# A change to a kernel

A Trainium2 kernel in raw Bass. Each change is traced through the code before it is run; then its result is given, and at the end why.

## The inputs

From the reference program:

~~~python
D_MODEL = 1024
BATCH = 1
SEQ = 256
DEPTH = 1
DEC_BATCH = 1
DEC_SEQ = 2048
PAST_LEN = 512
GRID_W = 64
N_HEADS = 8
QK_NOPE = 64
QK_ROPE = 32
V_HEAD = 64
Q_LORA = 256
KV_LORA = 128
ATTN_W = N_HEADS * V_HEAD
FNET_GROUPS = 8
FNET_CH = 64
FNET_W = FNET_GROUPS * FNET_CH
MIX_W = ATTN_W + FNET_W
IN_W = Q_LORA + KV_LORA + QK_ROPE + FNET_W
N_EXPERTS = 16
CAP_FACTOR = 2
D_EXPERT = 512
ROPE_BASE = 10000.0
EPS = 1e-6
Q_BLOCK = 128
kernel_name = 'hybrid_mla_fnet_ecmoe_diffusion_step'
_drawn_inputs = setup_inputs
def setup_inputs(seed: int = 0) -> dict:
    key = jax.random.key(seed)
    ks = jax.random.split(key, 32)
    f32 = jnp.float32
    def nrm(k, shape, scale):
        return jax.random.normal(k, shape, f32) * scale
    def gain(k, shape):
        return 1.0 + 0.02 * jax.random.normal(k, shape, f32)
    L = DEPTH
    return {
        'x_prompt': nrm(ks[0], (BATCH, SEQ, D_MODEL), 1.0),
        'x_sample': nrm(ks[1], (DEC_BATCH, DEC_SEQ, D_MODEL), 1.0),
        'cache_ckv': nrm(ks[2], (DEC_BATCH, DEPTH, PAST_LEN, KV_LORA), 1.0),
        'cache_kpe': nrm(ks[3], (DEC_BATCH, DEPTH, PAST_LEN, QK_ROPE), 1.0),
        'c': nrm(ks[4], (DEC_BATCH, D_MODEL), 1.0),
        'c_ctx': nrm(ks[5], (D_MODEL,), 1.0),
        'w_mod': nrm(ks[6], (L, D_MODEL, 6 * D_MODEL), 0.5 * D_MODEL ** -0.5),
        'b_mod': nrm(ks[7], (L, 6 * D_MODEL), 0.02),
        'norm1_g': gain(ks[8], (L, D_MODEL)),
        'w_in': nrm(ks[9], (L, D_MODEL, IN_W), D_MODEL ** -0.5),
        'q_norm_g': gain(ks[10], (L, Q_LORA)),
        'w_uq': nrm(ks[11], (L, Q_LORA, N_HEADS * (QK_NOPE + QK_ROPE)), Q_LORA ** -0.5),
        'kv_norm_g': gain(ks[12], (L, KV_LORA)),
        'w_ukv': nrm(ks[13], (L, KV_LORA, N_HEADS * (QK_NOPE + V_HEAD)), KV_LORA ** -0.5),
        'w_fmix': nrm(ks[14], (L, FNET_GROUPS, FNET_CH, FNET_CH), FNET_CH ** -0.5),
        'w_out': nrm(ks[15], (L, MIX_W, D_MODEL), MIX_W ** -0.5),
        'norm2_g': gain(ks[16], (L, D_MODEL)),
        'w_router': nrm(ks[17], (L, D_MODEL, N_EXPERTS), D_MODEL ** -0.5),
        'w_e_gate': nrm(ks[18], (L, N_EXPERTS, D_MODEL, D_EXPERT), D_MODEL ** -0.5),
        'w_e_up': nrm(ks[19], (L, N_EXPERTS, D_MODEL, D_EXPERT), D_MODEL ** -0.5),
        'w_e_down': nrm(ks[20], (L, N_EXPERTS, D_EXPERT, D_MODEL), D_EXPERT ** -0.5),
        'final_g': gain(ks[21], (D_MODEL,)),
    }
def setup_inputs(seed=0):
    import zlib
    import numpy as np
    out = dict(_drawn_inputs(seed))
    spreads = {}
    factors = {'cache_ckv': 8.0,
     'cache_kpe': 8.0,
     'norm1_g': 3.114,
     'q_norm_g': 8.0,
     'kv_norm_g': 3.076,
     'norm2_g': 8.0,
     'final_g': 2.75}
    for name, (base, spread) in spreads.items():
        noise = np.random.default_rng([zlib.crc32(name.encode()), seed]).standard_normal(out[name].shape)
        drawn = base * np.exp(spread * noise) if base else spread * noise
        out[name] = __import__('jax').numpy.asarray(drawn.astype(out[name].dtype))
    for name, factor in factors.items():
        out[name] = (out[name] * factor).astype(out[name].dtype)
    return out
~~~

## The kernel

This version passes the check below. Parts that the changes do not touch are left out, as marked.

~~~python
import numpy as np
from contextlib import ExitStack
import concourse.bass as bass
from concourse import mybir
F32 = mybir.dt.float32
BF16 = mybir.dt.bfloat16
F32R = mybir.dt.float32r
U32 = mybir.dt.uint32
ACT = mybir.ActivationFunctionType
ALU = mybir.AluOpType
AX = mybir.AxisListType
P = 128
D = 1024
DK = D // P
CTX, LAT, PAST = 256, 2048, 512
CT, LT, KC = CTX // P, LAT // P, PAST // P
NT = CT + LT
NTOK = CTX + LAT
KEYS = PAST + LAT + CTX
H = 8
NOPE, ROPE, VH = 64, 32, 64
QK = NOPE + ROPE
QL, KVL = 256, 128
FW = 512
LATW = QL + KVL + ROPE
NE = 16
CAP_L, CAP_C = 2 * LAT // NE, 2 * CTX // NE
DE = 512
EPS = 1e-6
SCALE = float(QK) ** -0.5
ROWW = D + NE
def is_int(n):
    return isinstance(n, int)
def active(n, first, last):
    return not is_int(n) or first <= n <= last
def wait_slot(eng, sem, m, per, depth):
    if not is_int(m) or m >= depth:
        eng.wait_ge(sem, (m - depth + 1) * per)
class Chain:
    def __init__(self, eng, sem, per, m):
        self.eng, self.sem, self.base, self.n, self.per = eng, sem, m * per, 0, per
    def link(self, ins):
        self.n += 1
        assert self.n <= self.per
        ins.then_inc(self.sem, 1)
        self.eng.wait_ge(self.sem, self.base + self.n)
class PoolWaits:
    def __init__(self, pool, passed):
        self.pool, self.passed = pool, passed
    def wait_ge(self, sem, value):
        self.pool.wait_ge(sem, value)
        if not is_int(value):
            self.pool.sem_inc(self.passed, 1)
    def Fori(self, *args):
        return self.pool.Fori(*args)
def run_steps(eng, step, loop_from, loop_to, last):
    for n in range(2 * loop_from):
        step(n, n % 2, n // 2)
    with eng.Fori(loop_from, loop_to) as j:
        step(2 * j, 0, j)
        step(2 * j + 1, 1, j)
    for n in range(2 * loop_to, last + 1):
        step(n, n % 2, n // 2)
def at(v, m):
    if is_int(m):
        return v[:, m]
    names = "abcd"[:len(v.shape) - 2]
    return v[:, bass.ds(m, 1)].rearrange(f"p o {' '.join(names)} -> p (o {names[0]}) {' '.join(names[1:])}")
def split_hi(dve, hi, src):
    return dve.tensor_copy(hi, src)
def split_lo(eng, lo, src, hi):
    return eng.tensor_tensor(lo, src, hi.bitcast(F32), ALU.subtract)
def program(nc, a, upto=99):
    with ExitStack() as ctx:
        sb = lambda name, shape, dt=F32: ctx.enter_context(nc.sbuf_tensor(name, shape, dt))
        pers = {
            "ident": sb("ident", [P, P]),
            "mods": sb("mods", [P, 6 * DK, 2]),
            "gs1": sb("gs1", [P, DK, 2]),
            "gs2": sb("gs2", [P, DK, 2]),
            "neg_half": sb("neg_half", [P, 1]),
            "AFF": sb("aff", [P, NT, NE]),
            "IDX": sb("slot_row", [P, NE, 3], U32),
            "sems": [],
        }
        modulation(nc, a, pers)
        if upto < 1:
# ... lines 88 to 109 stand in the diff
        if upto < 5:
            return
        with ExitStack() as ex:
            raw = [ex.enter_context(nc.sbuf_tensor(f"w_piece{r}", [P, DK, P], F32)) for r in range(ExpertWeights.RING)]
            loaded = [ex.enter_context(nc.semaphore(f"w_piece_loaded{r}")) for r in range(ExpertWeights.RING)]
            pers["expert_weights"] = ExpertWeights(a, raw, loaded)
            routing(nc, a, pers)
            if upto < 6:
                return
            experts(nc, a, pers)
        final_norm(nc, a, pers)
def clear_semaphores(nc, sems):
    nums = [s.num for s in sems]
    assert nums == list(range(nums[0], nums[0] + len(nums)))
    with nc.Block() as block:
        @block.gpsimd
        def _(pool):
            pool.sem_clear(range(nums[0], nums[0] + len(nums)))
def modulation(nc, a, t):
    NB, BC, NS = 12, 512, 3
    QT = BC // P
    with ExitStack() as x:
        sb = lambda name, shape, dt=F32: x.enter_context(nc.sbuf_tensor(name, shape, dt))
        sem = lambda name: t["sems"].append(x.enter_context(nc.semaphore(name))) or t["sems"][-1]
# ... lines 134 to 140 left out
        w_loaded = [sem(f"mod_w_loaded{s}") for s in range(NS)]
# ... lines 142 to 145 left out
        mods, gs1, gs2, ident = t["mods"], t["gs1"], t["gs2"], t["ident"]
        w_v = a["w_mod"][0].rearrange("(k p) n -> p k n", p=P)
        block = x.enter_context(nc.Block())
        @block.sync
        def _(sp):
            def load(n, s, i):
                if not is_int(i) or i >= 1:
                    sp.wait_ge(block_done, n - NS + 1)
                sp.dma_start(wm[s][:], w_v[:, :, bass.ds(n * BC, BC)]).then_inc(w_loaded[s], 16)
# ... lines 155 to 160 left out
        def _(pe):
            pe.wait_ge(vec_loaded, 96)
            nc.tensor.transpose(v_ps[:, 0:NROW], vrow[:], ident[0:NROW, 0:NROW]).then_inc(vecT_done, 1)
            pe.wait_ge(silu_done, 1)
            def block_of(n, s, i):
                pe.wait_ge(w_loaded[s], 16 * (i + 1))
                if not is_int(i) or i >= 1:
# ... lines 168 to 182 left out
        def _(act):
            act.dma_start(ident[:], a["k_ident"]).then_inc(vec_loaded, 16)
# ... lines 185 to 195 left out
            act.dma_start(a["s_gates"].rearrange("g k (j p) -> (g k j) p", p=P), gate_row[:]).then_inc(gates_stored, 16)
            act.wait_ge(gates_stored, 16)
        @block.vector
        def _(dve):
# ... lines 200 to 204 left out
            def add_bias(n, s):
                dve.wait_ge(block_done, n + 1)
                bias = bcol[:, bass.ds(n * QT, QT)].unsqueeze(2).to_broadcast([P, QT, 2])
                nc.vector.tensor_tensor(mods[:, bass.ds(n * QT, QT), :],
                                        mp[s][:, 0:2 * QT].rearrange("p (q k) -> p q k", k=2), bias,
                                        ALU.add).then_inc(block_read, 1)
# ... lines 211 to 216 left out
            link = Chain(dve, chain, 4, 0).link
            for g, (gs, seg) in enumerate(((gs1, 1), (gs2, 4))):
# ... lines 219 to 221 left out
                for kind in range(2):
                    nc.vector.tensor_copy(gate_col[:, g, kind, :],
                                          mods[:, (2 + 3 * g) * DK:(3 + 3 * g) * DK, kind]).then_inc(gates_ready, 1)
            dve.wait_ge(gateT_done, 1)
            nc.vector.tensor_copy(gate_row[:], v_ps[0:4 * DK, 0:P]).then_inc(gateT_copied, 1)
def mixing_in(nc, a, t):
    with ExitStack() as x:
        sb = lambda name, shape, dt=F32: x.enter_context(nc.sbuf_tensor(name, shape, dt))
        sem = lambda name: t["sems"].append(x.enter_context(nc.semaphore(name))) or t["sems"][-1]
        ps = lambda name: x.enter_context(nc.psum_tensor(name, [P, 512], F32))
        two = range(2)
# ... lines 233 to 238 left out
        xt = [sb(f"x{s}", [P, D]) for s in two]
        xn = [sb(f"xn{s}", [P, D]) for s in two]
        junk, junk_p = sb("junk", [P, D]), sb("junk_p", [P, QL + KVL])
        ssx = [sb(f"ssx{s}", [P, 1]) for s in two]
        msx, rsx = sb("msx", [P, 1]), [sb(f"rsx{s}", [P, 1]) for s in two]
        hT = [sb(f"hT{s}", [P, DK, P]) for s in two]
# ... lines 245 to 254 left out
        xT_ps = [ps("xT_ps0"), ps("xT_ps1")]
# ... lines 256 to 258 left out
        w_loaded, rows_loaded, cache_loaded = sem("in_w_loaded"), sem("in_rows_loaded"), sem("in_cache_loaded")
        x_loaded = [sem(f"in_x_loaded{s}") for s in two]
        st_stored = [sem(f"in_state_stored{s}") for s in two]
        q_stored = [sem(f"in_q_stored{s}") for s in two]
        ssx_done, rsx_done, xn_done, xT_done = sem("in_ssx"), sem("in_rsx"), sem("in_xn"), sem("in_xT")
        hTa, hTv = sem("in_hT_act"), sem("in_hT_dve")
# ... lines 265 to 272 left out
        mods, gs1, F, ckvT, kpeT, ident = (t[k] for k in ("mods", "gs1", "F", "ckvT", "kpeT", "ident"))
# ... lines 274 to 281 left out
        def _(sp):
            def load_x(n, s):
                wait_slot(sp, xn_done, n, 1, 2)
                src = xp[n * P:(n + 1) * P, :] if is_int(n) and n < CT else xs[bass.ds((n - CT) * P, P), :]
                sp.dma_start(xt[s][:], src).then_inc(x_loaded[s], 16)
            for n in two:
                load_x(n, n)
            sp.dma_start(w_in[:, :, 0:LATW], a["w_in"][0].rearrange("(k p) n -> p k n", p=P)[:, :, 0:LATW])\
                .then_inc(w_loaded, 16)
            sp.dma_start(w_in[:, :, LATW:], a["w_in"][0].rearrange("(k p) n -> p k n", p=P)[:, :, LATW:])\
                .then_inc(w_loaded, 16)
            sp.dma_start(w_uq[:], a["w_uq"][0].rearrange("(k p) n -> p k n", p=P)).then_inc(w_loaded, 16)
# ... lines 294 to 318 left out
        def _(act):
# ... lines 320 to 329 left out
            def step(n, s, j):
# ... lines 331 to 336 left out
                if active(n, 1, NT):
# ... lines 338 to 347 left out
                    nc.scalar.activation(junk_p[:, QL:], pa[o][:, QL:QL + KVL], ACT.Square,
                                         accum_out=ssp[o][:, 1:2]).then_inc(ssp_done, 1)
# ... lines 350 to 354 left out
                if active(n, 0, NT - 1):
                    kind = 0 if is_int(n) and n < CT else 1
# ... lines 357 to 537 left out
def fourier(nc, a, t):
    with ExitStack() as x:
        sb = lambda name, shape, dt=F32: x.enter_context(nc.sbuf_tensor(name, shape, dt))
        sem = lambda name: x.enter_context(nc.semaphore(name))
        two = range(2)
        FT, HT, QT = FW // P, LT // 2, LT // 4
# ... lines 544 to 564 left out
        F, out = t["F"], t["fmixT"]
# ... lines 566 to 694 left out
        if "s_fmixd" in a:
            x.close()
            with nc.Block() as b2, nc.semaphore("dbg") as ds:
# ... lines 698 to 703 left out
        sb = lambda name, shape, dt=F32: x.enter_context(nc.sbuf_tensor(name, shape, dt))
        sem = lambda name: x.enter_context(nc.semaphore(name))
# ... lines 706 to 709 left out
        nm, prob = sb("c_neg_max", [P, H, CT]), sb("c_probT", [P, H, CT, CTX])
# ... lines 711 to 733 left out
                nc.tensor.matmul(bank[HP + n][:, 0:H * VH], t["ckvT"][:, K0 + n * P:K0 + (n + 1) * P],
                                 wt[:, :, NOPE:], start=True, stop=True).then_inc(v_done, 1)
# ... lines 736 to 819 left out
def attention(nc, a, t):
    with ExitStack() as x:
        sb = lambda name, shape, dt=F32: x.enter_context(nc.sbuf_tensor(name, shape, dt))
        sem = lambda name: x.enter_context(nc.semaphore(name))
        two = range(2)
        CH = 512
        KL = PAST + LAT
        NS, TG = KL // P, CH // P
        NC = KL // CH
# ... lines 829 to 850 left out
        mx, nm = sb("chunk_max", [P, TG, NC]), sb("neg_max", [P, TG])
# ... lines 852 to 857 left out
        kv_ps = x.enter_context(nc.psum_tensor("kv_ps", [P, CH], F32))
        OT_ps = x.enter_context(nc.psum_tensor("OT_ps", [P, CH], F32))
        w_loaded, q_loaded, constants = sem("a_w_loaded"), sem("a_q_loaded"), sem("a_constants")
# ... lines 861 to 884 left out
                nc.tensor.matmul(kv_ps[0:NOPE, :], w_h[:, 0:NOPE], t["ckvT"][:, u * CH:(u + 1) * CH],
                                 start=True, stop=True).then_inc(unit_done, 1)
# ... lines 887 to 889 left out
                    last = nc.tensor.matmul(kv_ps[:, i * VH:(i + 1) * VH], t["ckvT"][:, n * P:(n + 1) * P],
                                            w_h[:, NOPE:], start=True, stop=True)
                last.then_inc(unit_done, 1)
        def dve_unit(dve, u, par, heads):
            dve.wait_ge(unit_done, heads * UNITS + u + 1)
            if u < NC:
                ps, cols = kv_ps[0:NOPE, :], slice(u * CH, (u + 1) * CH)
# ... lines 897 to 928 left out
                last = nc.tensor.matmul(row_ps[0:1, i * P:(i + 1) * P], nm[:, i:i + 1], t["ident"][:],
                                        start=True, stop=True)
            last.then_inc(row_done, 1)
        def act_row(act, j, g):
            act.wait_ge(row_done, group_done(j, g))
            nc.scalar.copy(qhi[g % QRING][QK:QK + 1, :], row_ps[0:1, :]).then_inc(row_copied, 1)
        def dve_q(dve, j, g):
            dve.wait_ge(q_loaded, (j * G + (g + 1)) * 16)
            raw = q_raw[:].rearrange("p t q -> p (t q)")
            split_hi(nc.vector, qhi[g % QRING][0:QK, :], raw).then_inc(q_hi_done, 1)
            dve.wait_ge(q_hi_done, j * G + g + 1)
            split_lo(nc.vector, qlo[g % QRING][:], raw, qhi[g % QRING][0:QK, :]).then_inc(q_split, 1)
        @block.sync
        def _(sync):
            sp = PoolWaits(sync, sp_passed)
            def load_w(h):
                sync.dma_start(w_h[:], a["w_ukv"][0][:, bass.ds(h * (NOPE + VH), NOPE + VH)]).then_inc(w_loaded, 16)
# ... lines 946 to 963 left out
            sp.wait_ge(q_loaded, 16 * (G * H // 2 + 2))
            sp.wait_ge(w_loaded, 16 * (H + 1))
        @block.tensor
        def _(pe):
# ... lines 968 to 977 left out
            with pe.Fori(0, H // 2) as j:
                def scores(s):
# ... lines 980 to 985 left out
                    keys = slice(n * P, (n + 1) * P)
# ... lines 987 to 1031 left out
        def _(act):
# ... lines 1033 to 1036 left out
            with act.Fori(0, H // 2) as j:
                def out_copied(g):
                    act.wait_ge(pv_done, done(j, (g + 1) * NS - 1, S))
                    act.wait_ge(ot_done, group_done(j, g - 1))
                    nc.scalar.copy(OTs[:], O_ps[0:VH + 1, :]).then_inc(o_copied, 1)
                for s in range(S):
# ... lines 1043 to 1045 left out
                    nc.scalar.activation(prob[s % RING][:], S_ps[s % 2][:], ACT.Exp, scale=SCALE).then_inc(exp_done, 1)
# ... lines 1047 to 1052 left out
        def _(dve):
# ... lines 1054 to 1057 left out
            rope = t["kpeT"][NOPE:QK, 0:KL]
# ... lines 1059 to 1061 left out
            for s in two:
                split_hi(nc.vector, khi[s][NOPE:QK, :], rope).then_inc(constants, 1)
                nc.vector.tensor_copy(khi[s][QK:QK + 1, :], ones[QK:QK + 1, 0:1].broadcast_to([1, KL]))\
                    .then_inc(constants, 1)
                nc.vector.tensor_copy(vhi[s][:, :, VH], ones[:]).then_inc(constants, 1)
                nc.vector.tensor_copy(vlo[s][:, :, VH], zeros[:]).then_inc(constants, 1)
            dve.wait_ge(constants, 10)
            for s in two:
                split_lo(nc.vector, klo[s][NOPE:QK, :], rope, khi[s][NOPE:QK, :]).then_inc(constants, 1)
# ... lines 1071 to 1076 left out
            with dve.Fori(0, H // 2) as j:
                def out_scaled(g):
                    dve.wait_ge(ot_done, group_done(j, g))
                    OT = OT_ps[:, 0:TG * (VH + 1)].rearrange("p (t d) -> p t d", t=TG)
                    nc.vector.reciprocal(rinv[:], OT[:, :, VH]).then_inc(inv_done, 1)
                    dve.wait_ge(inv_done, j * G + g + 1)
                    n = CT + (g % GH) * TG
                    dst = t["O"][:, n:n + TG, bass.ds((j * 2 + g // GH) * VH, VH)]
                    nc.vector.tensor_tensor(dst, OT[:, :, 0:VH], rinv[:].unsqueeze(2).broadcast_to([P, TG, VH]), ALU.mult)\
                        .then_inc(o_done, 1)
                for s in range(S):
# ... lines 1088 to 1092 left out
                    split_hi(nc.vector, phi[s % RING][:], prob[s % RING][:]).then_inc(p_hi_done, 1)
# ... lines 1094 to 1096 left out
                        dve_q(dve, j, g + 2)
                    if n == O_STEP and g >= 1:
                        out_scaled(g - 1)
                out_scaled(G - 1)
        @block.gpsimd
        def _(pool):
            pool.sem_inc(p_lo_done, PRIMED)
            pool = PoolWaits(pool, passed)
            with pool.Fori(0, H // 2) as j:
                for s in range(S):
                    pool.wait_ge(pv_done, done(j, s - RING, S))
                    pool.wait_ge(p_hi_done, done(j, s, S))
                    split_lo(nc.gpsimd, plo[s % RING][:], prob[s % RING][:], phi[s % RING][:]).then_inc(p_lo_done, 1)
        if "s_attnd" in a:
            x.close()
            with nc.Block() as b2, nc.semaphore("dbg2") as ds:
                @b2.sync
                def _(sp):
                    sp.dma_start(a["s_attnd"], t["O"][:]).then_inc(ds, 16)
                    sp.wait_ge(ds, 16)
def mixing_out(nc, a, t):
    with ExitStack() as x:
        sb = lambda name, shape, dt=F32: x.enter_context(nc.sbuf_tensor(name, shape, dt))
        sem = lambda name: x.enter_context(nc.semaphore(name))
# ... lines 1121 to 1179 stand in the diff
                sp.wait_ge(row_stored[s], 16 * (NT // 2))
# ... lines 1181 to 1292 stand in the diff
        sb = lambda name, shape, dt=F32: x.enter_context(nc.sbuf_tensor(name, shape, dt))
        sem = lambda name: x.enter_context(nc.semaphore(name))
        ps = lambda name: x.enter_context(nc.psum_tensor(name, [P, 512], F32))
        two = range(2)
        BITS = 30
        NONE = 512.0
        tri_f, tri, ones = sb("tri_f", [P, P]), sb("tri", [P, P], BF16), sb("ones_bf", [P, P], BF16)
        iota_f, iota = sb("iota_f", [P, CAP_L]), sb("iota", [P, CAP_L], BF16)
        pay_f, pay = sb("pay_f", [P, NT, 2]), sb("pay", [P, NT, 2], BF16)
        bit, cur, cand = (sb(n, [P, 2, NE], U32) for n in ("bit", "cur", "cand"))
        keep = sb("keep", [P, 2, NE])
        ge, cnt = sb("reaches", [P, NT, NE], BF16), sb("counts", [P, 2, NE], BF16)
        mk = sb("above_at", [P, NT, 2, NE], BF16)
        run = sb("tiles_before", [P, NT, 2, NE], BF16)
        total = sb("total", [P, 2, NE], BF16)
        above = sb("n_above", [P, 2, NE])
        pe_, pg = sb("pos_at", [P, NT, NE]), sb("pos_above", [P, NT, NE])
        pos = sb("pos", [P, NT, NE], BF16)
        hot = [sb(f"one_hot{s}", [P, LT, CAP_L], BF16) for s in two]
        hot_c = [sb(f"one_hot_ctx{s}", [P, CT, CAP_C], BF16) for s in two]
        ids = [sb(f"ids{s}", [P, 3, 2]) for s in two]
        n_ps, l_ps, c_ps = ps("count_ps"), ps("prefix_lat_ps"), ps("prefix_ctx_ps")
        id_ps = [ps(f"ids_ps{s}") for s in two]
# ... lines 1316 to 1319 left out
        AFF, IDX = t["AFF"], t["IDX"]
# ... lines 1321 to 1324 left out
        def _(sp):
            sp.dma_start(tri_f[:], a["k_before"]).then_inc(loaded, 16)
            sp.dma_start(iota_f[:], a["k_slots"].partition_broadcast(P)).then_inc(loaded, 16)
            sp.dma_start(pay_f[:], a["k_tile_part"].rearrange("(n p) q -> p n q", p=P)).then_inc(loaded, 16)
            W = t["expert_weights"]
            for i, name, f in W.first()[:W.RING]:
# ... lines 1331 to 1339 left out
        def _(dve):
            dve.sem_inc(id_chain, PRIMED)
            nc.vector.memset(bit[:], 1 << (BITS - 1))
            Chain(dve, v, 1, 0).link(nc.vector.memset(cur[:], 0))
            PER = 5
            with dve.Fori(0, BITS) as b:
                c = Chain(dve, v, PER, b)
                c.base = b * PER + 1
                c.link(nc.vector.tensor_tensor(cand[:], cur[:], bit[:], ALU.bitwise_or))
                for k, n0, n1 in groups:
                    ins = nc.vector.tensor_tensor(
                        ge[:, n0:n1], AFF[:, n0:n1],
                        cand[:, k].bitcast(F32).unsqueeze(1).to_broadcast([P, n1 - n0, NE]), ALU.is_ge)
                c.link(ins)
                with nc.allow_low_precision(reason="counts up to 16 are exact in bfloat16"):
                    for k, n0, n1 in groups:
                        ins = nc.vector.tensor_reduce(cnt[:, k], ge[:, n0:n1].rearrange("p n e -> p e n"), AX.X, ALU.add)
                ins.then_inc(counted, 1)
                c.link(nc.vector.tensor_scalar(bit[:], bit[:], 1, None, ALU.logical_shift_right))
                dve.wait_ge(totalled, b + 1)
                for k, capacity in ((0, CAP_C), (1, CAP_L)):
                    ins = nc.vector.scalar_tensor_tensor(keep[:, k], n_ps[:, k * NE:(k + 1) * NE], float(capacity),
# ... lines 1362 to 1366 left out
            for k, n0, n1 in groups:
# ... lines 1368 to 1370 left out
                ins = nc.vector.memset(run[:, n0], 0.0)
            c.link(ins)
            for k, n0, n1 in groups:
                for n in range(n0 + 1, n1):
                    c.link(nc.vector.tensor_tensor(run[:, n], run[:, n - 1], mk[:, n - 1], ALU.add))
                ins = nc.vector.tensor_tensor(total[:, k], run[:, n1 - 1, 0], mk[:, n1 - 1, 0], ALU.add)
            ins.then_inc(pre_ready, 1)
            dve.wait_ge(pre_done, 1)
            c.link(nc.vector.tensor_copy(above[:], n_ps[:, 0:2 * NE]))
            for k, n0, n1 in groups:
# ... lines 1381 to 1383 left out
                ins = nc.vector.tensor_scalar(pg[:, n0:n1], src[:, :, 0], -NONE, None, ALU.add)
# ... lines 1385 to 1391 left out
            def index(e, s):
                dve.wait_ge(ids_done, PRIMED + e + 1)
                nc.vector.tensor_copy(ids[s][:, 0:2, :], id_ps[s][:, 0:4])
                nc.vector.tensor_copy(ids[s][0:CAP_C, 2, :], id_ps[s][0:CAP_C, 4:6]).then_inc(ids_read, 1)
                dve.wait_ge(ids_read, e + 1)
                for lo, hi, rows in ((0, 2, P), (2, 3, CAP_C)):
                    dst = IDX[0:rows, bass.ds(e, 1), lo:hi].rearrange("p e h -> p (e h)")
                    ins = nc.vector.scalar_tensor_tensor(dst, ids[s][0:rows, lo:hi, 0], float(P),
                                                         ids[s][0:rows, lo:hi, 1], ALU.mult, ALU.add)
                ins.then_inc(id_chain, 1)
            with dve.Fori(0, NE // 2) as j:
                for s in two:
                    dve.wait_ge(ids_done, PRIMED + 2 * j)
                    for dst, n0, n1, w in ((hot_c[s], 0, CT, CAP_C), (hot[s], CT, NT, CAP_L)):
                        ins = nc.vector.tensor_tensor(
                            dst[:], iota[:, 0:w].unsqueeze(1).to_broadcast([P, n1 - n0, w]),
                            pos[:, n0:n1, bass.ds(2 * j + s, 1)].to_broadcast([P, n1 - n0, w]), ALU.is_equal)
                    ins.then_inc(hot_done, 1)
                for s in two:
                    index(2 * j + s, s)
            dve.wait_ge(id_chain, PRIMED + NE)
# ... lines 1413 to 1441 left out
class ExpertWeights:
    RING, NF = 6, DE // P
# ... lines 1444 to 1446 left out
    def first(self):
# ... lines 1448 to 1456 left out
def experts(nc, a, t):
    with ExitStack() as x:
        sb = lambda name, shape, dt=F32: x.enter_context(nc.sbuf_tensor(name, shape, dt))
        sem = lambda name: x.enter_context(nc.semaphore(name))
        ps = lambda name: x.enter_context(nc.psum_tensor(name, [P, 512], F32))
        two = range(2)
        C = CAP_L + CAP_C
        parts = ((0, P, 1), (P, P, 1), (CAP_L, CAP_C, 0))
        NF, HD = DE // P, D // 2
# ... lines 1466 to 1468 left out
        w_hi = {n: [sb(f"{n}_hi{f}", [P, DK, P], F32R) for f in range(NF)] for n in ("w_e_gate", "w_e_up", "w_e_down")}
        w_lo = {n: [sb(f"{n}_lo{f}", [P, DK, P], F32R) for f in range(NF)] for n in ("w_e_gate", "w_e_up", "w_e_down")}
        gate = sb("gate2_rows", [P, 2, D])
# ... lines 1472 to 1479 left out
        xT_ps = [ps(f"e_xT_ps{b}") for b in two]
        g_ps, u_ps = [ps(f"e_g_ps{b}") for b in two], [ps(f"e_u_ps{b}") for b in two]
        y_ps = [ps(f"e_y_ps{b}") for b in two]
        gate_loaded = sem("e_gate2_loaded")
        gathered = [sem(f"e_gathered{s}") for s in two]
        idx_ready, aff_done = sem("e_idx"), sem("e_slot_aff")
        whi_done, wlo_done = sem("e_w_hi"), sem("e_w_lo")
        xT_done, modulated = sem("e_xT"), [sem(f"e_modulated{b}") for b in two]
        xhi_done, xlo_done = sem("e_x_hi"), sem("e_x_lo")
        gu_done, silu_done, hid_done = sem("e_gate_up"), sem("e_silu"), sem("e_hid")
        hhi_done, hlo_done, y_done = sem("e_hid_hi"), sem("e_hid_lo"), sem("e_y")
        ys_done, added = sem("e_ys"), sem("e_added")
        mods, gs2, IDX, ident = (t[k] for k in ("mods", "gs2", "IDX", "ident"))
# ... lines 1493 to 1562 left out
        def _(act):
            def modulate(e, u):
# ... lines 1565 to 1568 left out
                for lo, hi, kind in ((0, CAP_L, 1), (CAP_L, C, 0)):
                    ins = nc.scalar.activation(xm[0][:, lo:hi], xT_ps[0][:, lo:hi], ACT.Identity,
# ... lines 1571 to 1598 left out
        def _(dve):
            dve.wait_ge(gate_loaded, 16)
            def stage_idx(e, s):
                for i, (_, n, _) in enumerate(parts):
                    src = IDX[0:n, bass.ds(e, 1), i:i + 1].rearrange("p e i -> p (e i)")
                    ins = nc.vector.tensor_copy(idx[s][i][0:n, :], src)
# ... lines 1605 to 1656 left out
            def transpose(e, s, rounds, k):
                b = k % 2
                if k == 0:
                    pe.wait_ge(gathered[s], 48 * rounds)
                wait_pos(pe, modulated[b], (DK // 2) * e + k // 2)
                for i, (c0, n, _) in enumerate(parts):
                    last = nc.tensor.transpose(xT_ps[b][:, c0:c0 + n], rows[s][0:n, i, k * P:(k + 1) * P],
                                               ident[0:n, 0:n])
                last.then_inc(xT_done, 1)
# ... lines 1666 to 1699 left out
def final_norm(nc, a, t):
    with ExitStack() as x:
        sb = lambda name, shape, dt=F32: x.enter_context(nc.sbuf_tensor(name, shape, dt))
        sem = lambda name: x.enter_context(nc.semaphore(name))
        NS = 6
        fg = sb("final_g_rows", [P, D])
        xt = [sb(f"z{s}", [P, D]) for s in range(NS)]
        sq = [sb(f"z_sq{s}", [P, D]) for s in range(2)]
        yt = [sb(f"y{s}", [P, D]) for s in range(NS)]
        ss, rs = [sb(f"z_ss{s}", [P, 1]) for s in range(NS)], [sb(f"z_rs{s}", [P, 1]) for s in range(NS)]
        ms = [sb(f"z_ms{s}", [P, 1]) for s in range(NS)]
        g_loaded = sem("z_g_loaded")
        loaded, stored = [sem(f"z_loaded{s}") for s in range(NS)], [sem(f"z_stored{s}") for s in range(NS)]
        ss_done, ms_done, rs_done, y_done = sem("z_ss"), sem("z_ms"), sem("z_rs"), sem("z_y")
# ... lines 1714 to 1783 left out
    cols = np.tile(np.arange(64, dtype=f32), LAT // 64)
# ... lines 1785 to 1798 left out
    for kind, n in enumerate((CTX, LAT)):
# ... lines 1800 to 1824 left out
~~~

## The check

Each version is built for the chip and then run in the instruction-level simulator with its race detector on. The run must end, and the outputs must be finite and agree with the reference within bounds. A version can fail by a data race, a semaphore race, a deadlock, NaN or inf, wrong values, a read of memory that it has not written, or a refusal by the build. The simulator fills memory that was never written with NaN and refuses most reads of bytes that still belong to an earlier tile. The race detector takes semaphore waits and drains, with what follows from them, as order. Queue order serves between TensorE's matmuls and transposes, except in the row-tile case below; on another engine it does not order a compute instruction's write after an earlier compute instruction's read, whatever the distance. It also counts as data races, when nothing orders them, two engines on one PSUM bank and 32-partition quadrant, reads included; two matmuls from different row tiles of one tiling mode into one bank and quadrant; and two Pool instructions in which different Q7 cores both read or both write the same 16 partitions, the cores being counted from each operand's start partition. A wait on an engine's compute instruction covers its earlier compute instructions. Most reads of SBUF or PSUM bytes last written under another tensor's name are refused, padding included.

## Change 1, to the kernel above

~~~diff
--- before.py
+++ after.py
@@ -88,22 +88,20 @@
             return
         with ExitStack() as mid:
             sbm = lambda name, shape, dt=F32: mid.enter_context(nc.sbuf_tensor(name, shape, dt))
-            pers["ckvT"] = sbm("ckvT", [P, KEYS])
-            pers["kpeT"] = sbm("kpeT", [QK, KEYS])
-            fmix = mid.enter_context(nc.sbuf_tensor("fmixT", [P, FW // P, NTOK], F32))
-            pers["fmixT"] = fmix
-            with ExitStack() as fs:
-                pers["F"] = fs.enter_context(nc.sbuf_tensor("f_in", [P, NT, FW], F32))
+            pers["fmixT"] = sbm("fmixT", [P, FW // P, NTOK])
+            pers["F"] = pers["O"] = sbm("f_in_attn_out", [P, NT, FW])
+            with ExitStack() as keys:
+                pers["ckvT"] = keys.enter_context(nc.sbuf_tensor("ckvT", [P, KEYS], F32))
+                pers["kpeT"] = keys.enter_context(nc.sbuf_tensor("kpeT", [QK, KEYS], F32))
                 mixing_in(nc, a, pers)
                 clear_semaphores(nc, pers["sems"])
                 if upto < 2:
                     return
                 fourier(nc, a, pers)
-            if upto < 3:
-                return
-            pers["O"] = mid.enter_context(nc.sbuf_tensor("attn_out", [P, NT, H * VH], F32))
-            context_attention(nc, a, pers)
-            attention(nc, a, pers)
+                if upto < 3:
+                    return
+                context_attention(nc, a, pers)
+                attention(nc, a, pers)
             if upto < 4:
                 return
             mixing_out(nc, a, pers)
@@ -1121,59 +1119,67 @@
         ps = lambda name: x.enter_context(nc.psum_tensor(name, [P, 512], F32))
         two = range(2)
         FT, HD = FW // P, D // 2
-        w_out = sb("w_out_sb", [P, DK, D])
+        w_raw = [sb(f"w_out_raw{s}", [P, D]) for s in two]
+        w_hi, w_lo = sb("w_out_hi", [P, DK, D], F32R), sb("w_out_lo", [P, DK, D], F32R)
         w_r = sb("w_router_sb", [P, DK, NE])
         gate = sb("gate1_rows", [P, 2, D])
         xt = [sb(f"o_x{s}", [P, D]) for s in two]
-        o_st = [sb(f"o_attn{s}", [P, FW]) for s in two]
-        fT = [sb(f"o_fmixT{s}", [P, FT, P]) for s in two]
-        aT = [sb(f"o_attnT{s}", [P, FT, P]) for s in two]
-        yg = [sb(f"gated{s}", [P, D]) for s in two]
+        o_st = sb("o_attn", [P, FW])
+        f_hi = [sb(f"o_fmixT_hi{s}", [P, FT, P], F32R) for s in two]
+        f_lo = [sb(f"o_fmixT_lo{s}", [P, FT, P], F32R) for s in two]
+        aT_hi, aT_lo = sb("o_attnT_hi", [P, FT, P], F32R), sb("o_attnT_lo", [P, FT, P], F32R)
+        yg, junk = sb("gated", [P, D]), sb("o_junk", [P, D], BF16)
         x2 = [sb(f"x2_{s}", [P, D]) for s in two]
         row = [sb(f"row{s}", [P, ROWW]) for s in two]
-        hT = [sb(f"h2T{s}", [P, DK, P]) for s in two]
-        ex = [sb(f"aff_exp{s}", [P, NE]) for s in two]
+        hT = sb("h2T", [P, DK, P])
+        ex, se = [sb(f"aff_exp{s}", [P, NE]) for s in two], [sb(f"o_se{s}", [P, 1]) for s in two]
         ss, rs = [sb(f"o_ss{s}", [P, 1]) for s in two], [sb(f"o_rs{s}", [P, 1]) for s in two]
-        ms, nm, se = sb("o_ms", [P, 1]), sb("o_nm", [P, 1]), [sb(f"o_se{s}", [P, 1]) for s in two]
-        ri = sb("o_ri", [P, 1])
+        ms, nm, ri = sb("o_ms", [P, 1]), sb("o_nm", [P, 1]), sb("o_ri", [P, 1])
         aT_ps, l_ps = ps("o_aT_ps"), ps("o_logit_ps")
         y_ps = [[ps(f"o_y_ps{s}{h}") for h in two] for s in two]
         xT_ps = [ps(f"o_xT_ps{h}") for h in two]
-        w_loaded = sem("o_w_loaded")
+        rest_loaded, w_loaded = sem("o_rest_loaded"), [sem(f"o_w_loaded{s}") for s in two]
+        whi_done, wlo_done = sem("o_w_hi"), sem("o_w_lo")
         x_loaded = [sem(f"o_x_loaded{s}") for s in two]
         acc_stored, row_stored = [sem(f"o_acc_st{s}") for s in two], [sem(f"o_row_st{s}") for s in two]
-        staged, aT_done, aT_copied, y_done = sem("o_staged"), sem("o_aT"), sem("o_aT_copied"), sem("o_y")
+        fhi_done, flo_done, o_staged = sem("o_f_hi"), sem("o_f_lo"), sem("o_o_staged")
+        aT_done, ahi_done, alo_done, y_done = sem("o_aT"), sem("o_aT_hi"), sem("o_aT_lo"), sem("o_y")
         gated, added, ss_done, rs_done = sem("o_gated"), sem("o_added"), sem("o_ss_done"), sem("o_rs_done")
         xn_done, xT_done, hTa, hTv = sem("o_xn"), sem("o_xT"), sem("o_hTa"), sem("o_hTv")
         l_done, nm_done, ex_done, aff_done = sem("o_logits"), sem("o_nm_done"), sem("o_ex"), sem("o_aff")
         pchain, vchain, passed = sem("o_pool_chain"), sem("o_dve_chain"), sem("o_pool_waits_passed")
         mods, gs2, O, fmixT, AFF, ident = (t[k] for k in ("mods", "gs2", "O", "fmixT", "AFF", "ident"))
         SH = 3 * DK
+        HK = DK // 2
+        W_ORDER = [(i + FT) % DK for i in range(DK)]
         xp, xs = a["x_prompt"][0], a["x_sample"][0]
         block = x.enter_context(nc.Block())
         def kind(n):
             return 0 if is_int(n) and n < CT else 1
         def run(eng, step):
-            run_steps(eng, step, 2, NT // 2, NT)
+            run_steps(eng, step, 2, NT // 2 - 1, NT + 1)
         @block.sync
         def _(sp):
+            w_v = a["w_out"][0].rearrange("(k p) n -> p k n", p=P)
             def step(n, s, j):
                 if active(n, 0, NT - 1):
                     wait_slot(sp, added, n, 1, 2)
                     src = xp[n * P:(n + 1) * P, :] if kind(n) == 0 else xs[bass.ds((n - CT) * P, P), :]
                     sp.dma_start(xt[s][:], src).then_inc(x_loaded[s], 16)
                     if is_int(n) and n == 0:
-                        w_v = a["w_out"][0].rearrange("(k p) n -> p k n", p=P)
-                        sp.dma_start(w_out[:, FT:, :], w_v[:, FT:, :]).then_inc(w_loaded, 16)
-                        sp.dma_start(w_out[:, 0:FT, :], w_v[:, 0:FT, :]).then_inc(w_loaded, 16)
-                        sp.dma_start(gate[:], a["s_gates"][0].partition_broadcast(P)).then_inc(w_loaded, 16)
-                        sp.dma_start(w_r[:], a["w_router"][0].rearrange("(k p) n -> p k n", p=P)).then_inc(w_loaded, 16)
+                        for i, k in enumerate(W_ORDER):
+                            if i >= 2:
+                                sp.wait_ge(whi_done, i - 1)
+                                sp.wait_ge(wlo_done, i - 1)
+                            sp.dma_start(w_raw[i % 2][:], w_v[:, k, :]).then_inc(w_loaded[i % 2], 16)
                 if active(n, 1, NT):
-                    m, o, jm = n - 1, 1 - s, j - (1 - s)
+                    m, o = n - 1, 1 - s
                     sp.wait_ge(added, m + 1)
                     sp.dma_start(a["s_acc"][bass.ds(m * P, P), :], x2[o][:]).then_inc(acc_stored[o], 16)
+                if active(n, 2, NT + 1):
+                    m = n - 2
                     sp.wait_ge(aff_done, 2 * (m + 1))
-                    sp.dma_start(a["s_rows"][bass.ds(m * P, P), :], row[o][:]).then_inc(row_stored[o], 16)
+                    sp.dma_start(a["s_rows"][bass.ds(m * P, P), :], row[s][:]).then_inc(row_stored[s], 16)
             run(sp, step)
             for s in two:
                 sp.wait_ge(acc_stored[s], 16 * (NT // 2))
@@ -1181,112 +1187,163 @@
         @block.gpsimd
         def _(pool):
             pool = PoolWaits(pool, passed)
+            def stage(m, s):
+                wait_slot(pool, y_done, m, 1, 2)
+                split_hi(nc.gpsimd, f_hi[s][:], fmixT[:, :, bass.ds(m * P, P)]).then_inc(fhi_done, 1)
+                wait_slot(pool, aT_done, m, 1, 1)
+                nc.gpsimd.tensor_copy(o_st[:], at(O, m)).then_inc(o_staged, 1)
+            stage(0, 0)
             def step(n, s, j):
-                if active(n, 0, NT - 1):
-                    wait_slot(pool, y_done, n, 1, 2)
-                    nc.gpsimd.tensor_copy(fT[s][:], fmixT[:, :, bass.ds(n * P, P)]).then_inc(staged, 1)
-                    nc.gpsimd.tensor_copy(o_st[s][:], at(O, n)).then_inc(staged, 1)
+                o = 1 - s
                 if active(n, 1, NT):
-                    m, o, jm = n - 1, 1 - s, j - (1 - s)
+                    m = n - 1
+                    pool.wait_ge(gated, 2 * (m + 1))
+                    pool.wait_ge(x_loaded[o], 16 * (j + s))
+                    wait_slot(pool, acc_stored[o], j - 1 + s, 16, 1)
+                    wait_slot(pool, xn_done, m, 1, 2)
+                    nc.gpsimd.tensor_tensor(x2[o][:], yg[:], xt[o][:], ALU.add).then_inc(added, 1)
+                if active(n, 0, NT - 2):
+                    stage(n + 1, o)
+                if active(n, 1, NT):
                     pool.wait_ge(ss_done, m + 1)
                     c = Chain(pool, pchain, 1, m)
                     c.link(nc.gpsimd.tensor_scalar(ms[:], ss[o][:], 1.0 / D, EPS, ALU.mult, ALU.add))
                     nc.gpsimd.tensor_tensor(rs[o][:], ms[:], t["neg_half"][:], ALU.pow).then_inc(rs_done, 1)
-                if active(n, 0, NT - 1):
-                    pool.wait_ge(gated, 2 * (n + 1))
-                    pool.wait_ge(x_loaded[s], 16 * (j + 1))
-                    wait_slot(pool, acc_stored[s], j, 16, 1)
-                    wait_slot(pool, xn_done, n, 1, 2)
-                    nc.gpsimd.tensor_tensor(x2[s][:], yg[s][:], xt[s][:], ALU.add).then_inc(added, 1)
             run(pool, step)
         @block.scalar
         def _(act):
+            act.dma_start(gate[:], a["s_gates"][0].partition_broadcast(P)).then_inc(rest_loaded, 16)
+            act.dma_start(w_r[:], a["w_router"][0].rearrange("(k p) n -> p k n", p=P)).then_inc(rest_loaded, 16)
+            for i, k in enumerate(W_ORDER):
+                act.wait_ge(w_loaded[i % 2], 16 * (i // 2 + 1))
+                nc.scalar.copy(w_hi[:, k, :], w_raw[i % 2][:]).then_inc(whi_done, 1)
             def step(n, s, j):
+                o = 1 - s
                 if active(n, 0, NT - 1):
                     act.wait_ge(aT_done, n + 1)
-                    nc.scalar.copy(aT[s][:], aT_ps[:]).then_inc(aT_copied, 1)
-                if active(n, 1, NT):
-                    m, o = n - 1, 1 - s
+                    wait_slot(act, y_done, n, 1, 1)
+                    nc.scalar.copy(aT_hi[:], aT_ps[:]).then_inc(ahi_done, 1)
+                if active(n, 2, NT + 1):
+                    m = n - 2
                     act.wait_ge(xT_done, 2 * m + 1)
-                    wait_slot(act, l_done, m, 1, 2)
-                    for k in range(DK // 2):
-                        nc.scalar.activation(hT[o][:, k, :], xT_ps[0][:, k * P:(k + 1) * P], ACT.Identity,
+                    wait_slot(act, l_done, m, 1, 1)
+                    for k in range(HK):
+                        nc.scalar.activation(hT[:, k, :], xT_ps[0][:, k * P:(k + 1) * P], ACT.Identity,
                                              scale=gs2[:, k, kind(m):kind(m) + 1],
                                              bias=mods[:, SH + k, kind(m):kind(m) + 1]).then_inc(hTa, 1)
+                if active(n, 1, NT):
+                    m = n - 1
+                    act.wait_ge(added, m + 1)
+                    wait_slot(act, rs_done, m, 1, 2)
+                    wait_slot(act, ss_done, m, 1, 1)
+                    nc.scalar.activation(junk[:], x2[o][:], ACT.Square, accum_out=ss[o][:]).then_inc(ss_done, 1)
+                if active(n, 2, NT + 1):
+                    m = n - 2
                     act.wait_ge(nm_done, m + 1)
                     wait_slot(act, aff_done, m, 2, 2)
-                    nc.scalar.activation(ex[o][:], l_ps[:, 0:NE], ACT.Exp, bias=nm[:], accum_out=se[o][:])\
+                    nc.scalar.activation(ex[s][:], l_ps[:, 0:NE], ACT.Exp, bias=nm[:], accum_out=se[s][:])\
                         .then_inc(ex_done, 1)
-                if active(n, 0, NT - 1):
-                    act.wait_ge(added, n + 1)
-                    wait_slot(act, rs_done, n, 1, 2)
-                    wait_slot(act, row_stored[s], j, 16, 1)
-                    wait_slot(act, xT_done, n, 2, 2)
-                    nc.scalar.activation(row[s][:, 0:D], x2[s][:], ACT.Square, accum_out=ss[s][:]).then_inc(ss_done, 1)
             run(act, step)
         @block.vector
         def _(dve):
-            dve.wait_ge(w_loaded, 64)
+            def f_rest(m, s):
+                dve.wait_ge(fhi_done, m + 1)
+                wait_slot(dve, y_done, m, 1, 2)
+                split_lo(nc.vector, f_lo[s][:], fmixT[:, :, bass.ds(m * P, P)], f_hi[s][:]).then_inc(flo_done, 1)
+            f_rest(0, 0)
+            for i, k in enumerate(W_ORDER):
+                dve.wait_ge(whi_done, i + 1)
+                split_lo(nc.vector, w_lo[:, k, :], w_raw[i % 2][:], w_hi[:, k, :]).then_inc(wlo_done, 1)
+                if i == FT - 1:
+                    dve.wait_ge(ahi_done, 1)
+                    split_lo(nc.vector, aT_lo[:], aT_ps[:], aT_hi[:]).then_inc(alo_done, 1)
+            dve.wait_ge(rest_loaded, 32)
             def step(n, s, j):
+                o = 1 - s
                 if active(n, 1, NT):
-                    m, o, jm = n - 1, 1 - s, j - (1 - s)
-                    dve.wait_ge(rs_done, m + 1)
-                    nc.vector.tensor_scalar(row[o][:, 0:D], x2[o][:], rs[o][:], None, ALU.mult).then_inc(xn_done, 1)
-                if active(n, 0, NT - 1):
-                    dve.wait_ge(y_done, n + 1)
+                    m = n - 1
+                    dve.wait_ge(y_done, m + 1)
+                    wait_slot(dve, added, m, 1, 1)
                     for h in two:
-                        nc.vector.tensor_tensor(yg[s][:, h * HD:(h + 1) * HD], y_ps[s][h][:],
-                                                gate[:, kind(n), h * HD:(h + 1) * HD], ALU.mult).then_inc(gated, 1)
-                if active(n, 1, NT):
+                        nc.vector.tensor_tensor(yg[:, h * HD:(h + 1) * HD], y_ps[o][h][:],
+                                                gate[:, kind(m), h * HD:(h + 1) * HD], ALU.mult).then_inc(gated, 1)
+                if active(n, 2, NT + 1):
+                    m = n - 2
                     dve.wait_ge(xT_done, 2 * m + 2)
-                    wait_slot(dve, l_done, m, 1, 2)
-                    for k in range(DK // 2, DK):
-                        nc.vector.tensor_scalar(hT[o][:, k, :], xT_ps[1][:, (k - DK // 2) * P:(k - DK // 2 + 1) * P],
+                    wait_slot(dve, l_done, m, 1, 1)
+                    for k in range(HK, DK):
+                        nc.vector.tensor_scalar(hT[:, k, :], xT_ps[1][:, (k - HK) * P:(k - HK + 1) * P],
                                                 gs2[:, k, kind(m):kind(m) + 1], mods[:, SH + k, kind(m):kind(m) + 1],
                                                 ALU.mult, ALU.add).then_inc(hTv, 1)
+                if active(n, 1, NT - 1):
+                    dve.wait_ge(ahi_done, n + 1)
+                    wait_slot(dve, y_done, n, 1, 1)
+                    split_lo(nc.vector, aT_lo[:], aT_ps[:], aT_hi[:]).then_inc(alo_done, 1)
+                if active(n, 0, NT - 2):
+                    f_rest(n + 1, o)
+                if active(n, 1, NT):
+                    m = n - 1
+                    dve.wait_ge(rs_done, m + 1)
+                    wait_slot(dve, row_stored[o], j - 1 + s, 16, 1)
+                    nc.vector.tensor_scalar(row[o][:, 0:D], x2[o][:], rs[o][:], None, ALU.mult).then_inc(xn_done, 1)
+                if active(n, 2, NT + 1):
+                    m = n - 2
                     dve.wait_ge(l_done, m + 1)
+                    wait_slot(dve, ex_done, m, 1, 1)
                     nc.vector.tensor_reduce(nm[:], l_ps[:, 0:NE], AX.X, ALU.max, negate=True).then_inc(nm_done, 1)
                     dve.wait_ge(ex_done, m + 1)
-                    Chain(dve, vchain, 1, m).link(nc.vector.reciprocal(ri[:], se[o][:]))
-                    nc.vector.tensor_scalar(row[o][:, D:], ex[o][:], ri[:], None, ALU.mult).then_inc(aff_done, 1)
-                    nc.vector.tensor_scalar(at(AFF, m), ex[o][:], ri[:], None, ALU.mult).then_inc(aff_done, 1)
+                    Chain(dve, vchain, 1, m).link(nc.vector.reciprocal(ri[:], se[s][:]))
+                    nc.vector.tensor_scalar(row[s][:, D:], ex[s][:], ri[:], None, ALU.mult).then_inc(aff_done, 1)
+                    nc.vector.tensor_scalar(at(AFF, m), ex[s][:], ri[:], None, ALU.mult).then_inc(aff_done, 1)
+                    dve.wait_ge(aff_done, 2 * (m + 1))
             run(dve, step)
         @block.tensor
         def _(pe):
-            pe.wait_ge(w_loaded, 64)
+            def product(s, k, st_hi, st_lo, tile0, first, last):
+                if tile0:
+                    pe.wait_ge(wlo_done, W_ORDER.index(k) + 1)
+                for h in two:
+                    cols = slice(h * HD, (h + 1) * HD)
+                    nc.tensor.matmul(y_ps[s][h][:], st_hi, w_hi[:, k, cols], start=first, stop=False)
+                    nc.tensor.matmul(y_ps[s][h][:], st_hi, w_lo[:, k, cols], start=False, stop=False)
+                    ins = nc.tensor.matmul(y_ps[s][h][:], st_lo, w_hi[:, k, cols], start=False, stop=last)
+                return ins
             def step(n, s, j):
+                o, tile0 = 1 - s, is_int(n) and n == 0
                 if active(n, 0, NT - 1):
-                    pe.wait_ge(staged, 2 * (n + 1))
-                    wait_slot(pe, aT_copied, n, 1, 1)
+                    pe.wait_ge(o_staged, n + 1)
+                    wait_slot(pe, alo_done, n, 1, 1)
                     for k in range(FT):
-                        last = nc.tensor.transpose(aT_ps[:, k * P:(k + 1) * P], o_st[s][:, k * P:(k + 1) * P], ident[:])
+                        last = nc.tensor.transpose(aT_ps[:, k * P:(k + 1) * P], o_st[:, k * P:(k + 1) * P], ident[:])
                     last.then_inc(aT_done, 1)
                     wait_slot(pe, gated, n, 2, 2)
+                    pe.wait_ge(flo_done, n + 1)
                     for k in range(FT):
-                        for h in two:
-                            nc.tensor.matmul(y_ps[s][h][:], fT[s][:, k, :], w_out[:, FT + k, h * HD:(h + 1) * HD],
-                                             start=(k == 0), stop=False)
-                    pe.wait_ge(aT_copied, n + 1)
+                        product(s, FT + k, f_hi[s][:, k, :], f_lo[s][:, k, :], tile0, k == 0, False)
+                if active(n, 2, NT + 1):
+                    m = n - 2
+                    if is_int(m) and m == 0:
+                        pe.wait_ge(rest_loaded, 32)
+                    wait_slot(pe, ex_done, m, 1, 1)
+                    for k in range(DK):
+                        pe.wait_ge((hTa, hTv)[k // HK], m * HK + k % HK + 1)
+                        last = nc.tensor.matmul(l_ps[:, 0:NE], hT[:, k, :], w_r[:, k, :], start=(k == 0),
+                                                stop=(k == DK - 1))
+                    last.then_inc(l_done, 1)
+                if active(n, 0, NT - 1):
+                    pe.wait_ge(alo_done, n + 1)
                     for k in range(FT):
-                        for h in two:
-                            last = nc.tensor.matmul(y_ps[s][h][:], aT[s][:, k, :], w_out[:, k, h * HD:(h + 1) * HD],
-                                                    start=False, stop=(k == FT - 1))
+                        last = product(s, k, aT_hi[:, k, :], aT_lo[:, k, :], tile0, False, k == FT - 1)
                     last.then_inc(y_done, 1)
                 if active(n, 1, NT):
-                    m, o = n - 1, 1 - s
+                    m = n - 1
                     pe.wait_ge(xn_done, m + 1)
                     for b in two:
-                        wait_slot(pe, (hTa, hTv)[b], m, DK // 2, 1)
-                        for k in range(DK // 2):
-                            c0 = (b * (DK // 2) + k) * P
+                        wait_slot(pe, (hTa, hTv)[b], m, HK, 1)
+                        for k in range(HK):
+                            c0 = (b * HK + k) * P
                             last = nc.tensor.transpose(xT_ps[b][:, k * P:(k + 1) * P], row[o][:, c0:c0 + P], ident[:])
                         last.then_inc(xT_done, 1)
-                    wait_slot(pe, ex_done, m, 1, 1)
-                    for k in range(DK):
-                        pe.wait_ge((hTa, hTv)[k // (DK // 2)], m * (DK // 2) + k % (DK // 2) + 1)
-                        last = nc.tensor.matmul(l_ps[:, 0:NE], hT[o][:, k, :], w_r[:, k, :], start=(k == 0),
-                                                stop=(k == DK - 1))
-                    last.then_inc(l_done, 1)
             run(pe, step)
 def routing(nc, a, t):
     with ExitStack() as x:
~~~

### Trace

1. Hunks in order.
- `program`: `F` and `O` become one tensor `f_in_attn_out` [P, NT, FW]. `ckvT` and `kpeT` move into an inner stack closed before `mixing_out`.
- `mixing_out` declarations: `w_out` becomes a two-slot `w_raw` plus `w_hi` and `w_lo` (F32R). `f_hi`/`f_lo` have two slots; `aT_hi`/`aT_lo`, `o_st`, `yg` and `hT` become single; `junk` is new. Semaphores are renamed and added.
- `run` goes to `run_steps(eng, step, 2, NT // 2 - 1, NT + 1)`.
- SP: weights arrive in eight pieces behind `whi_done`/`wlo_done`, and row stores move to n-2.
- Pool: `stage` runs ahead by one tile, and the residual add moves to n-1.
- ACT: issues the gate and router loads, then splits eight weight pieces, then takes its steps.
- DVE: `f_rest(0, 0)`, eight weight remainders with an `aT_lo` split inside, then its steps.
- PE: three products per tile piece, with logits two tiles late.

2. Shared `F`/`O`. `H * VH` = 512 = `FW`, so shapes agree, and both dictionary keys hold one tensor under one name. `fourier` reads `F` before `context_attention` and `attention` write `O`; these are successive calls. The bodies of `fourier` and `context_attention` are left out in large part, so the exact order inside them is not visible. Nothing printed reads `F` after `fourier`. `ckvT` and `kpeT` stay open through `attention`, their last printed reader.

3. SBUF in `mixing_out`, bytes per partition.
- `w_raw` 8192, `w_hi` + `w_lo` 65536, `w_r` 512, `gate` 8192, `xt` 8192, `o_st` 2048: 92672.
- `f_hi` 4096, `f_lo` 4096, `aT_hi` + `aT_lo` 4096, `yg` 4096, `junk` 2048: 111104.
- `x2` 8192, `row` 8320, `hT` 4096: 131712. Small ones: `ex` 128, `se`, `ss`, `rs` 24, `ms`, `nm`, `ri` 12: 131876.
- Outside: `fmixT` 36864, `f_in_attn_out` 36864, and `ident` 512, `mods` 384, `gs1` + `gs2` 128, `neg_half` 4, `AFF` 1152, `IDX` 192 = 2372. Total 207976.
The Trainium skill's page on SBUF gives 224 KiB active less 16 KiB of descriptor scratch, that is about 208 KiB. The total fits with about 4,800 to spare, and rounding about ten small tensors up to 32 bytes costs under 300. PSUM: `aT_ps`, `l_ps`, four `y_ps` and two `xT_ps` make 8 banks of 2 KiB, exactly full.

4. Step ranges. NT = 18, so static n = 0..3, loop j = 2..7 (n = 4..15), static n = 16..19. In the loop every `active` is true for a symbolic n. The ranges 0..16, 1..17, 1..18, 0..17 and 2..19 all contain 4..15, so no trip runs outside its range. Symbolic m = n - 2 starts at 2 = CT, so `kind(m)` = 1 is right.

5. Weight pieces, first trips. FT = 4, DK = 8, `W_ORDER` = 4,5,6,7,0,1,2,3. SP loads i = 0 and 1 with no wait; for i >= 2 it runs `sp.wait_ge(whi_done, i - 1)` and `sp.wait_ge(wlo_done, i - 1)`, so piece i-2 has been read by both engines before its slot is overwritten. ACT waits `w_loaded[i % 2]` at `16 * (i // 2 + 1)`, one load in flight per semaphore, so a full count means landed data. Slot reuse is safe. Liveness is a separate matter.

6. Question: can DVE get through its preamble? First `f_rest(0, 0)` waits `fhi_done` >= 1. Pool's `stage(0, 0)` has integer m = 0, so both `wait_slot` calls emit nothing; it increments `fhi_done` and `o_staged`. DVE goes on.
- i = 0..3: DVE waits `whi_done` >= i + 1 and raises `wlo_done` to 4.
- At i = 3, `if i == FT - 1:` holds, so DVE executes `dve.wait_ge(ahi_done, 1)` before i = 4.

7. Who raises `ahi_done`? Only `nc.scalar.copy(aT_hi[:], aT_ps[:]).then_inc(ahi_done, 1)` in ACT's `step`. ACT reaches `step` only after its whole preamble `for i, k in enumerate(W_ORDER)`, all eight pieces. Running that by hand:
- i = 4: SP needs `whi_done` >= 3 and `wlo_done` >= 3. Both are met; the piece loads and ACT copies it, `whi_done` 5.
- i = 5: SP needs both >= 4. DVE has given `wlo_done` = 4. It loads, ACT copies, `whi_done` 6.
- i = 6: SP needs `whi_done` >= 5, met, and `wlo_done` >= 5. The fifth `wlo_done` is DVE's i = 4, which comes after its wait on `ahi_done`.
- ACT at i = 6 waits `w_loaded[0]` >= 64, meaning loads i = 0, 2, 4 and 6. Only 48 have come.

8. Is there any way out of that ring? `wlo_done` has no increment outside DVE's preamble. `w_loaded[0]` has none outside SP's loop. `ahi_done` has no earlier producer, and no `sem_inc` primes it. The PE side does not help: `aT_done` reaches 1 as soon as `o_staged` is 1, but ACT is not there to read `aT_ps`. So DVE waits on ACT, ACT on SP's load, SP on DVE. The values are fixed counts that do not depend on timing: the ring closes on every schedule.

9. What the other engines do meanwhile. PE in step 0 runs the fmix products for pieces 4..7, whose `wlo_done` waits of 1..4 are met, then waits `alo_done` >= 1 for good. Pool runs to `gated` >= 2 in step 1, or stops sooner in `stage(1, 1)` on `wait_slot(pool, aT_done, 1, 1, 1)`, which is met. Neither feeds the ring.

10. Accesses made before the stall, checked for an earlier fault. `w_raw` reads by ACT and DVE follow the loads through `w_loaded` and `whi_done`. `f_hi[0]` is read by DVE after `fhi_done`, and PE reads `f_lo[0]` after `flo_done`, which follows `fhi_done` through DVE. `o_st` slot 0 is rewritten for tile 1 only after `aT_done` 1, so after PE's transposes. ACT never reaches `aT_ps`, so no bank meets two engines.

11. Operand legality. F32R hi and lo feed both matmul sides, as in pairs of one dtype; the lo splits read the hi through `bitcast(F32)`. `split_lo(nc.vector, aT_lo[:], aT_ps[:], aT_hi[:])` has one PSUM input, as the Trainium skill's page on PSUM allows for VectorE, but gives [P, 512] against [P, 4, 128]. The element counts agree; whether the builder objects to the shape is not shown in any printed line. Pool touches no PSUM in the new code.

12. Weighing. The certain fault is the wait ring in the preamble of `mixing_out`: DVE at `ahi_done` >= 1, ACT at `w_loaded[0]` >= 64, SP at `wlo_done` >= 5. Earlier phases show no printed race from the shared `F`/`O`, space fits, and the shape mismatch stays only a possibility. The forecast is that the run stops in `mixing_out` before the first tile's attention half is multiplied, as a deadlock.

Verdict before the run: it deadlocks (chance of passing: 3 in 100).

### Result

The version deadlocked.

~~~text
DeadlockException: Deadlock detected!
simulate(): machine quiescent with 13 timeline(s) still parked — deadlock:
  Core 0: ACT waits for SP, SP waits for DVE, DVE waits for ACT.
  The program has branches, so an instruction said to be still to come may never run.
  Core 0: ACT is stuck at I-9320 (TensorCopy, kernel.py:1219): o_w_loaded0 (Sem214) is 48 and must be >= 64. SP I-9035 (DMACopy, kernel.py:1174) would add 16, but SP is stuck at it.
  Core 0: SP is stuck at I-9035 (DMACopy, kernel.py:1174): o_w_lo (Sem217) is 4 and must be >= 5. DVE I-9488 (TensorTensor, kernel.py:72) would add 1, but comes 1 instruction after I-9486, where DVE is stuck; 3 more instructions would add to it.
  Core 0: DVE is stuck at I-948
~~~

## Trying a fix

Steps 6 to 8 found this ring: ACT at `o_w_loaded0` 48 of 64, SP at `o_w_lo` 4 of 5, DVE (its line is cut) at `ahi_done`. The `aT_lo` split must follow DVE's eight weight remainders, which need nothing from ACT's steps.

~~~diff
--- before.py
+++ after.py
@@ -1255,7 +1255,6 @@
                 dve.wait_ge(whi_done, i + 1)
                 split_lo(nc.vector, w_lo[:, k, :], w_raw[i % 2][:], w_hi[:, k, :]).then_inc(wlo_done, 1)
-                if i == FT - 1:
-                    dve.wait_ge(ahi_done, 1)
-                    split_lo(nc.vector, aT_lo[:], aT_ps[:], aT_hi[:]).then_inc(alo_done, 1)
+            dve.wait_ge(ahi_done, 1)
+            split_lo(nc.vector, aT_lo[:], aT_ps[:], aT_hi[:]).then_inc(alo_done, 1)
             dve.wait_ge(rest_loaded, 32)
             def step(n, s, j):
~~~

DVE raises `wlo_done` to 8 without `ahi_done`, so SP loads every piece and ACT reaches step 0, copies `aT_hi` and frees DVE. PE needs `alo_done` 1 only after the fmix products. Later steps show no ring: each wait names an earlier step or an earlier part of the same one, and buffer reuse is covered. No tensor or count is added. The remaining risk lies in numerics and left-out phases. Chance of passing: 88 in 100.

The patched version passed the check.

The run confirms that the ring is gone and that every later wait is met in the simulator; on a chip the patched version was not run. The patch cures the fault and adds no semaphore wait. It gives up one overlap: tile 0's `aT_lo` split, which the change put after four weight remainders, now follows all eight, and PE's attention half of that tile with it. The try's sentence that the split must follow all eight is too strict: SP's last load, i = 7, needs `wlo_done` at only 6, so after six remainders ACT can leave its preamble and raise `ahi_done`. The numerics and later phases, left open by the forecast, also passed.

## Why change 1 failed

The rule is the code's own: a wait whose increment sits behind it in the ring never completes. Before the change nothing could close one here: SP issued the `w_out` loads with no wait between them, and DVE's only preamble wait was `dve.wait_ge(w_loaded, 64)`. A chip would stall too (not run); the Trainium skill's page on debugging hangs lists unsatisfiable semaphore waits as a cause.

The trace in hindsight. Steps 6 to 8 decided it. Step 9 is false in "or stops sooner in `stage(1, 1)`": that wait needs `aT_done` at 1, which PE's transposes give, so Pool goes on to `gated` at 2 in step 1. Step 10's "`o_st` slot 0" is false too: `o_st` is a single buffer. The space total of 207976 bytes recounts correctly. The doubt in step 11, the [P, 512] operand against [P, 4, 128], is settled for the build and simulator: the patched version keeps that line. Step 2 left the inside of `fourier` and `context_attention` open, as those lines are left out; the patched version keeps the shared `F`/`O` tensor and passed.

To carry over. When a preamble loop gains a wait on a result that another engine produces only in its main steps, check whether that engine can leave its own preamble before the wait is met, counting how many ring loads the waiting engine still has to release.
